# A change to a kernel

A Trainium2 kernel in raw Bass. Each change is traced through the code before it is run; then its result is given, and at the end why.

## The inputs

From the reference program:

~~~python
D_MODEL = 1024
BATCH = 1
SEQ = 1024
DEPTH = 1
CHUNK = 64
S5_WIDTH = 512
S5_GROUP = 16
S5_GROUPS = S5_WIDTH // S5_GROUP
S5_STATE = 64
CONV_WIDTH = 512
CONV_K = 3
ATTN_HEADS = 8
HEAD_DIM = 64
ATTN_WIDTH = ATTN_HEADS * HEAD_DIM
Q_BLOCK = 128
N_BRANCH = 3
MIX_WIDTH = S5_WIDTH + CONV_WIDTH + ATTN_WIDTH
D_FF = 4 * D_MODEL
IN_WIDTH = S5_WIDTH + 3 * CONV_WIDTH + 3 * ATTN_WIDTH + ATTN_HEADS + N_BRANCH * D_MODEL
EPS = 1e-6
NEG_INF = -1e30
N_HEADS = 4
MIX_W = N_HEADS * HEAD_DIM
N_BRANCH_2 = 4
ATT_LEFT_CHUNKS = 8
ATT_BAND = (ATT_LEFT_CHUNKS + 1) * CHUNK
REL_MAX = 256
REL_SIZE = REL_MAX + CHUNK
NEG_BIG = -1e30
HG_BLOCK = 16
LOG_FLOOR = 1e-30
GM_BLOCK = 128
GM_GROUPS = N_HEADS
GM_GROUP_W = MIX_W // GM_GROUPS
CONV_W = 4
LRU_C = 8.0
FFN_HIDDEN = ((8 * D_MODEL // 3 + 255) // 256) * 256
IN_SIZES = [MIX_W] * 11 + [N_BRANCH_2 * D_MODEL]
IN_COLS = sum(IN_SIZES)
_first_inputs = second_inputs
_narrow_inputs = second_inputs
def setup_inputs(seed=0):
    out = dict(first_inputs(seed))
    for name, value in second_inputs(seed + 1).items():
        if name != "x":
            out[name + "_2"] = value
    return out
def setup_inputs(seed=0):
    import zlib
    import numpy as np
    out = dict(_drawn_inputs(seed))
    spreads = {}
    factors = {'b_gate': 8.0,
     's5_a_re': 8.0,
     's5_b_re': 3.307,
     's5_b_im': 3.329,
     's5_c_re': 3.293,
     's5_c_im': 3.295}
    for name, (base, spread) in spreads.items():
        noise = np.random.default_rng([zlib.crc32(name.encode()), seed]).standard_normal(out[name].shape)
        drawn = base * np.exp(spread * noise) if base else spread * noise
        out[name] = __import__('jax').numpy.asarray(drawn.astype(out[name].dtype))
    for name, factor in factors.items():
        out[name] = (out[name] * factor).astype(out[name].dtype)
    return out
~~~

## The kernel

This version passes the check below. Parts that the changes do not touch are left out, as marked.

~~~python
import math
from contextlib import ExitStack, contextmanager
import numpy as np
import concourse.bass as bass
from concourse import mybir
from concourse.alu_op_type import AluOpType as ALU
P = 128
L = 1024
D = 1024
KT = D // P
HALF = 512
HD = 64
EPS = 1e-6
S5_G, S5_P, S5_H = 32, 64, 16
PAIRS = S5_G // 2
T = 8
CH = L // T
FOX_HEADS = 8
FF1 = 4096
# ... lines 20 to 22 left out
HID2 = 2816
# ... lines 24 to 33 left out
AQ, AK, AV, BQ, BF, BI, BG, CU, CV, DX, DG, GATE2 = 0, 2, 4, 6, 8, 10, 12, 14, 16, 18, 20, 22
# ... lines 35 to 46 left out
class Lane:
    def __init__(self, engine, sem, start):
        self.engine, self.sem = engine, sem
        self.n = start
        self.here = self.per = 0
        self.unit = 1
        COUNTERS.append(self)
        engine.sem_inc(sem, start)
    def after(self, *marks):
        for m in marks:
            if m is not None:
                self.engine.wait_ge(m[0], m[1])
        return self.engine
    def then(self, *marks):
        return self.after((self.sem, self.n), *marks)
    def mark(self, instruction):
        instruction.then_inc(self.sem, self.unit)
        self.n = self.n + self.unit
        self.here += self.unit
        return (self.sem, self.n)
    def last(self):
        return (self.sem, self.n)
    def turn_ago(self, mark):
        return (self.sem, mark[1] - self.per)
class Count(Lane):
    def __init__(self, sem, unit=16):
        self.sem, self.unit = sem, unit
        COUNTERS.append(self)
        self.n = self.here = self.per = 0
@contextmanager
def loop(nc, turns, per):
    start = {c: c.n for c in per}
    fixed = {c: c.n for c in COUNTERS if c not in per}
    with nc.Fori(0, turns) as i:
# ... lines 81 to 83 left out
        assert all(c.here == per[c] for c in per), [(c.sem.name, c.here) for c in per]
        assert all(c.n is fixed[c] for c in fixed), [c.sem.name for c in fixed if c.n is not fixed[c]]
    for c in per:
        c.n, c.per = start[c] + turns * per[c], 0
def build(nc, t, out):
    COUNTERS.clear()
    with ExitStack() as ctx:
        _build(nc, ctx, t, out)
def _build(nc, ctx, t, out):
    def sb(at, name, shape, dt=F32, line=LINE):
        fill = -(-(-nc.sbuf_base // 32) * 32) % line // 4
# ... lines 95 to 100 stand in the diff
        return nc.dram_tensor(name, shape, F32, kind="Internal").ap()
    proj1, proj2 = scratch("proj1", (N1, P, L)), scratch("proj2", (N2, P, L))
# ... lines 103 to 108 stand in the diff
    V = Lane(nc.vector, sem("vector"), 1024)
    A = Lane(nc.scalar, sem("scalar"), 1024)
    G = Lane(nc.gpsimd, sem("gpsimd"), 1024)
    PE = Lane(nc.tensor, sem("tensor"), 1024)
    load = Count(sem("load"))
    store = Count(sem("store"))
    loads = [Count(sem(f"load{n}")) for n in range(2)]
    stores = [Count(sem(f"store{n}")) for n in range(2)]
    outs = [Count(sem(f"out{n}")) for n in range(2)]
    x_in_sem = [Count(sem(f"x_in{n}")) for n in range(KT)]
    u_in = [Count(sem(f"u_in{n}")) for n in range(4)]
    s5_in = Count(sem("s5_in"))
    dl_in = Count(sem("dl_in"))
    lru_in = Count(sem("lru_in"))
    hg_in = [Count(sem(f"hg_in{n}")) for n in range(2)]
    glu_in = [Count(sem(f"glu_in{n}")) for n in range(2)]
    qk_in = Count(sem("qk_in"))
# ... lines 126 to 131 stand in the diff
        def __init__(self, tiles, n_tiles, points):
            self.tiles, self.n_tiles, self.points = tiles, n_tiles, points
            self.done = self.passed = 0
            self.base, self.ahead, self.aim = 0, 0.0, n_tiles
# ... lines 136 to 175 left out
    raw = sb(ctx, "w_raw", [P, 2, KT * P])
    whi = sb(ctx, "w_hi", [P, 2, KT * P], F32R)
    wlo = sb(ctx, "w_lo", [P, 2, KT * P], F32R)
    pair = [ctx.enter_context(nc.psum_tensor(f"pair{i}", [P, L], F32)) for i in range(2)]
    wide = ctx.enter_context(nc.psum_tensor("wide", [P, L], F32))
# ... lines 181 to 187 stand in the diff
    vec_ready = load.mark(SP.dma_start(vec[:], t["vec"]))
    G.mark(G.then().memset(ident[:], 0.0))
    G.mark(G.then().affine_select(out=ident[:], in_=ident[:], compare_op=ALU.not_equal, fill=1.0, base=0,
                                  pattern=[[-1, P]], channel_multiplier=1))
    G.mark(G.then().memset(causal[:], 0.0))
    G.mark(G.then().affine_select(out=causal[:], in_=causal[:], compare_op=ALU.is_ge, fill=-1e30, base=0,
                                  pattern=[[-1, P]], channel_multiplier=1))
    ones_ready = G.mark(G.then().memset(ones[:], 1.0))
    s_raw = [sem("raw0"), sem("raw1")]
    s_whi = sem("whi")
    s_split = sem("split")
    s_mm = sem("mm")
    for s, e in ((s_whi, nc.scalar), (s_split, nc.gpsimd), (s_mm, nc.tensor)):
        e.sem_inc(s, 2)
    used = {"units": 0, "blocks": 0}
    def split_unit(b, slot, fills, pieces=1):
        nc.scalar.wait_ge(s_raw[slot], 16 * fills)
        nc.scalar.wait_ge(s_mm, b + 1)
        nc.scalar.copy(whi[:, slot, :], raw[:, slot, :]).then_inc(s_whi, 1)
        nc.gpsimd.wait_ge(s_whi, b + 3)
        n = KT * P // pieces
        for at in range(0, KT * P, n):
            last = nc.gpsimd.tensor_tensor(wlo[:, slot, at:at + n], raw[:, slot, at:at + n],
                                           whi[:, slot, at:at + n].bitcast(F32), ALU.subtract)
        last.then_inc(s_split, 1)
    def fetch_unit(b, slot):
        if not (isinstance(b, int) and b < 2):
            SP.wait_ge(s_split, b + 1)
        SP.dma_start(raw[:, slot, :], t["stream"][b]).then_inc(s_raw[slot], 16)
    for n in range(2):
        fetch_unit(n, n)
# ... lines 219 to 225 stand in the diff
            reads, out_pair = pair_read[at], pair[at]
            for k in range(tiles):
                n = o * tiles + k if packed else 8 * o + k
# ... lines 229 to 237 stand in the diff
                hi, lo = rhs(o, k)
                w_hi, w_lo = (x[:, slot, w * P:(w + 1) * P] for x in (whi, wlo))
                for n_pass, (wt, a) in enumerate(((w_hi, hi), (w_hi, lo), (w_lo, hi))):
                    for h in range(2):
                        last = nc.tensor.matmul(out_pair[:, h * HALF:(h + 1) * HALF], wt, a[:, h * HALF:(h + 1) * HALF],
                                                start=k == 0 and n_pass == 0, stop=k == tiles - 1 and n_pass == 2)
                if w == 7 or (not packed and k == tiles - 1):
                    last.then_inc(s_mm, 1)
# ... lines 246 to 252 left out
    def stage(turns, per_turn, n_out, tiles, rhs, evict, per=None, ahead=False):
        if ahead:
            b = used["units"] + 1
            split_unit(b, b % 2, b // 2 + 1)
        if turns == 1:
            for _ in products(0, used["units"], per_turn, n_out, tiles, rhs, evict):
                pass
        else:
            assert per_turn % 2 == 0 and n_out % 2 == 0
            per = dict(per or {})
            per.update({c: n_out // 2 for c in pair_read})
            with loop(nc, turns, per) as i:
                for _ in products(i, used["units"], per_turn, n_out, tiles, rhs, evict, ahead):
                    pass
        advance(turns * per_turn, turns * n_out)
    def advance(units, blocks):
        used["units"] += units
        used["blocks"] += blocks
    pair_read = [Count(sem(f"pair_read{n}"), 1) for n in range(2)]
    for c in pair_read:
        nc.vector.sem_inc(c.sem, 1)
        c.n = 1
    def act_rhs(o, k):
# ... lines 276 to 291 left out
    def spread_inv_sqrt(rstd, scale, mark, g=1, rows=False, between=None):
        t_ = tok[:, 0:L // P * g]
# ... lines 294 to 315 left out
    class TwoBlocks:
        def __init__(self, tiles, rhs, split=False, final=False, called=False):
# ... lines 318 to 322 left out
        def tile(self, o, h, k):
# ... lines 324 to 332 left out
            if k == 0 and h == 0:
                nc.tensor.wait_ge(s_split, b + 3)
# ... lines 335 to 340 left out
            if k == self.tiles - 1:
                if h == 0:
                    self.ready[o, h] = PE.mark(last)
                else:
                    last.then_inc(s_mm, 1)
# ... lines 346 to 365 left out
    def half_root(n, ps, scale, mark, rows=None):
# ... lines 367 to 383 left out
    def bridge(tail, tail_evict, y, squares, x, x_ready, sq, gain, out_dram, next_gain, head=None, head_evict=None,
               last_square=None):
# ... lines 386 to 403 left out
        added, split, done = {}, {}, {0: [], 1: []}
# ... lines 405 to 482 left out
    def last_of(last, y, sq, mark):
        last.extend([sq, A.mark(A.after(mark, G.last()).activation(sq, y, ACT.Square))])
    def square_sum(y, sq, squares, mark):
        a = A.mark(A.after(mark, G.last()).activation(sq, y, ACT.Square))
        G.mark(G.after(a).tensor_tensor(squares, squares, sq, ALU.add))
    def to_dram(dst, row, buf, n=2):
        def evict(i, o, psum, ready, read):
            slot = o % 2
            stored = outs[slot].last()
            done = read(V.after(ready, stored).tensor_tensor(buf[:, slot, :], psum[:], rs[:], ALU.mult))
            SP.wait_ge(*done)
            outs[slot].mark(SP.dma_start(dst[i * n + (row + o)], buf[:, slot, :]))
# ... lines 495 to 506 left out
    def transposes(dst, src, n, width, src_mark, rows=P, free=None, between=None, after=None):
        done = free
# ... lines 509 to 525 left out
    def short_conv(at, stored):
# ... lines 527 to 529 left out
        def fetch(i):
            for row in (X_, B_, C_):
                SP.wait_ge(*stored[row + i])
            if i:
                SP.wait_ge(*convolved[i - 1])
                SP.wait_ge(*stores[1].last())
# ... lines 536 to 560 left out
    def attention(heads, tiles, src, rows, stored, mixed, row0, head_bias, add_bias, name, beside, first_queue=nc.sync):
        entered, settled = [x.last() for x in (V, A, G, PE, load, store, *loads)], [x.last() for x in stores]
        for engine in (nc.vector, nc.scalar, nc.gpsimd, nc.sync):
            for m in entered:
                engine.wait_ge(*m)
        NT = L // P
        halves = src.rearrange("b (h p) n -> (b h) p n", h=2)
        with ExitStack() as at:
# ... lines 569 to 577 left out
            def fetch(h):
                queue = SP if h else first_queue
                if h:
                    SP.wait_ge(*split[h - 1])
# ... lines 582 to 718 left out
        loaded, diagonal, read, parts = {}, {}, {}, []
# ... lines 720 to 1183 left out
    def hgrn(constants, stored):
        NT = L // P
# ... lines 1186 to 1379 left out
    def gmlp_lru(ops, stored, freed):
        for engine in (nc.vector, nc.scalar, nc.gpsimd, SP):
            for s, n in freed:
                engine.wait_ge(s, n)
        for row in range(CU, GATE2):
            SP.wait_ge(*stored[row])
# ... lines 1386 to 1391 left out
    def gmlp(at, ops, x):
        NT = L // P
# ... lines 1394 to 1396 left out
        sq = vt[:].rearrange("p k n m -> p k (n m)")
# ... lines 1398 to 1449 left out
        for mark in freed:
# ... lines 1451 to 1462 left out
        convolved, read = [], None
# ... lines 1464 to 1482 left out
        for fn, dst in ((ACT.Tanh, la), (ACT.Exp, r)):
# ... lines 1484 to 1507 left out
    class Operands:
        def __init__(self, at, n_in, name):
            self.hi, self.lo = (sb(at, name + n, [P, n_in, L], F32R) for n in "hl")
# ... lines 1511 to 1516 left out
        def split_turned(self, n, at):
            src = self.hi[:, at, :].bitcast(F32).rearrange("p (j m) -> p m j", j=T)
            hi, lo = (x[:, n, :].rearrange("p (m j) -> p m j", j=T) for x in (self.hi, self.lo))
            a = A.mark(A.after(self.arrived[n]).copy(hi, src))
            self.ready[n] = V.mark(V.after(a).tensor_tensor(lo, src, hi.bitcast(F32), ALU.subtract))
        def split(self, first, end):
            for n in range(first, end):
                hi, lo = self.hi[:, n, :], self.lo[:, n, :]
# ... lines 1525 to 1530 left out
    def merge(ops, proj, gate_row, branches, gate_bias, gates, sums, parts, stored, rows_stored, late_splits):
        tiles = 12 // branches if branches == 3 else 2
        n_out = KT * branches
        fetched, opened, high = {}, {}, {}
# ... lines 1535 to 1548 left out
        def evict(i, o, psum, ready, read):
            block, br = o // branches, o % branches
            part, g, m = parts[br % 2], gates[br], sums[block % len(sums)]
            if o == 0:
                V.after(*rows_stored())
            if br == 0:
                done = read(V.then(ready, opened[o]).tensor_tensor(m, g, psum[:], ALU.mult))
            else:
                free = (G.sem, G.n - (branches == 4 and br > 1))
                done = read(V.then(ready, opened[o], free).tensor_tensor(part, g, psum[:], ALU.mult))
# ... lines 1559 to 1568 left out
            later = len(sums) > 1
# ... lines 1570 to 1579 left out
        stage(1, n_out * tiles // 8, n_out, tiles, rhs, evict)
        barrier()
        yield
    mixed_in = [Count(sem(f"mixed_in{n}")) for n in range(12)]
# ... lines 1584 to 1592 stand in the diff
        y, sq, squares = late.y, late.sq, late.squares
        G.mark(G.then().memset(squares[:], 0.0))
        merged = V.last()
        nc.tensor.wait_ge(V.sem, V.n - 2)
        x_ready = [x_in_sem[k].mark(SP.dma_start(late.hl[:, k, :].bitcast(F32), x_dram[k])) for k in range(KT)]
        def rhs(o, k):
            if o == 0 and k == KT - 1:
                PE.after(merged)
            return act_rhs(o, k)
        def evict(i, o, psum, ready, read):
            dst = y[:, bass.ds(i * 2 + o, 1), :].rearrange("p a n -> p (a n)")
            square_sum(dst, sq[:], squares[:], read(V.after(ready).tensor_copy(dst, psum[:])))
        def tail_evict(o, half, psum, ready, read):
            dst = y[:, 6 + o, half]
            a = read(A.after(ready).copy(dst, psum))
            if o and half.start:
                last_of(last_square, dst, sq[:, half], a)
            else:
                square_sum(dst, sq[:, half], squares[:, half], a)
        stage(3, 2, 2, KT, rhs, evict, per={A: 2, G: 2}, ahead=True)
# ... lines 1613 to 1698 stand in the diff
        def evict(o, half, psum, ready, read):
            v = read(V.after(ready).tensor_tensor(buf[:, o, half], psum, rs[:, half], ALU.mult))
            if half.start:
                SP.wait_ge(*v)
                outs[o].mark(SP.dma_start(dst[row + o], buf[:, o, :]))
        return evict
    x_in = t["x"]
    PE.after(ones_ready)
    with ExitStack() as at:
# ... lines 1708 to 1712 left out
        stored = {}
        def evict(i, o, psum, ready, read):
            row = rows[o]
            if U_ <= row < U_ + 4:
                evict_u(row - U_, o % 2, psum, ready, read)
            else:
                to_dram(proj1, row - o, buf)(i, o, psum, ready, read)
            stored[row] = outs[o % 2].last()
# ... lines 1721 to 1746 left out
        with Woven(products(0, used["units"], n, n, KT, act_rhs, evict), n * KT, 1) as w:
# ... lines 1748 to 1765 left out
            next(merging)
            ops.split(4, 8)
        advance(n, n)
        next(merging)
# ... lines 1770 to 1777 stand in the diff
        stored = {row: outs[row - AQ].last() for row in (AQ, AQ + 1)}
        rows = [AK, AV, AK + 1, AV + 1, *range(BQ, N2)]
        def evict(i, o, psum, ready, read):
            to_dram(proj2, rows[o] - o, buf)(i, o, psum, ready, read)
            stored[rows[o]] = outs[o % 2].last()
        with Woven(products(0, used["units"], 52, 52, KT, act_rhs, evict), 52 * KT, 1) as w:
# ... lines 1784 to 1795 left out
                            [(V.last(), A.last()), (), (), [s.last() for s in outs]], lambda: [s.last() for s in outs], {})
            next(merging)
        advance(52, 52)
# ... lines 1799 to 1806 stand in the diff
def _tiles(w):
    k, n = w.shape
    return w.reshape(k // P, P, n // P, P).transpose(2, 0, 1, 3)
# ... lines 1810 to 1815 stand in the diff
    f = np.pad(w_in[:, n_f:n_f + FOX_HEADS], ((0, 0), (0, P - FOX_HEADS)))
    w = _tiles(w_in[:, :n_f])
    conv = [w[row + n:row + n + 1] for n in range(4) for row in (X_, B_, C_)]
    parts = [_tiles(f), w[U_:U_ + 1], w[U_ + 2:X_], w[Q_:F_], *conv, _tiles(w_in[:, n_f + FOX_HEADS:])]
# ... lines 1820 to 1827 stand in the diff
    parts.append(_tiles(x["w_out_2"][0]))
# ... lines 1829 to 1837 stand in the diff
    def cols(v):
        return v.reshape(-1, P).T
    pairs = lambda v: v.reshape(PAIRS, P).T
# ... lines 1841 to 1852 left out
    def diagonal(blocks, n):
        m, k, _ = blocks.shape
# ... lines 1855 to 1889 left out
~~~

## The check

Each version is built for the chip and then run in the instruction-level simulator with its race detector on. The run must end, and the outputs must be finite and agree with the reference within bounds. A version can fail by a data race, a semaphore race, a deadlock, NaN or inf, wrong values, a read of memory that it has not written, or a refusal by the build. The simulator fills memory that was never written with NaN and refuses most reads of bytes that still belong to an earlier tile.

## Change 1, to the kernel above

~~~diff
--- before.py
+++ after.py
@@ -95,6 +95,10 @@
         if 4 * math.prod(shape[1:]) >= line and fill:
             at.enter_context(nc.sbuf_tensor(name + "_fill", [P, fill], F32))
         return at.enter_context(nc.sbuf_tensor(name, shape, dt))
+    def twins(at, name, shape):
+        with ExitStack() as first:
+            plain = sb(first, name, shape)
+        return plain, sb(at, name + "_r", shape, F32R)
     def sem(name):
         return ctx.enter_context(nc.semaphore(name))
     def scratch(name, shape):
@@ -103,6 +107,8 @@
     mixed1 = scratch("mixed1", (12, P, L))
     mixed2 = scratch("mixed2", (8, P, L))
     x0, x1, x2, x3 = (scratch(n, (KT, P, L)) for n in ("x0", "x1", "x2", "x3"))
+    hidden1, hidden2 = scratch("hidden1", (FF1 // P, P, L)), scratch("hidden2", (HID2 // P, P, L))
+    sums1, sums2 = scratch("sums1", (FF1 // P // 2, P, 2, L)), scratch("sums2", (HID2 // P // 2, P, 2, L))
     fox_cum = scratch("fox_cum", (FOX_HEADS, L))
     fox_log = scratch("fox_log", (P, L * FOX_HEADS // P))
     s5_u = scratch("s5_u", (4 * P, T, CH))
@@ -126,6 +132,9 @@
     v_in = Count(sem("v_in"))
     x0_out = Count(sem("x0_out"))
     bias_load = [Count(sem(f"bias{n}")) for n in range(2)]
+    hid_out = [Count(sem(f"hid_out{n}")) for n in range(2)]
+    hid_sum = Count(sem("hid_sum"))
+    hid_in = [[Count(sem(f"hid_in{m}{n}")) for n in range(KT)] for m in range(2)]
     SP = nc.sync
     background = []
     class Woven:
@@ -181,7 +190,7 @@
     bank = [ctx.enter_context(nc.psum_tensor(f"bank{i}", [P, HALF], F32)) for i in (6, 7)]
     act_hi = sb(ctx, "act_hi", [P, KT, L], F32R)
     act_lo = sb(ctx, "act_lo", [P, KT, L], F32R)
-    rs = sb(ctx, "rs", [P, L])
+    rs, rs_r = twins(ctx, "rs", [P, L])
     def col(name, i):
         at = VEC[name][0]
         return vec[:, at + i:at + i + 1]
@@ -219,7 +228,7 @@
     def first_split():
         split_unit(0, 0, 1)
         fetch_unit(2, 0)
-    def products(i, base, per_turn, n_out, tiles, rhs, evict, ahead=False):
+    def products(i, base, per_turn, n_out, tiles, rhs, evict, ahead=False, own=None):
         packed = n_out * tiles == 8 * per_turn
         for o in range(n_out):
             at = (used["blocks"] + o) % 2
@@ -229,9 +238,10 @@
                 w, slot = n % 8, (base + n // 8) % 2
                 b = i * per_turn + (base + n // 8)
                 if w == 0:
-                    if not ahead:
+                    if not ahead and (own is None or n // 8 + 1 < own):
                         split_unit(b + 1, 1 - slot, i * (per_turn // 2) + ((base + n // 8 + 1) // 2 + 1))
-                    fetch_unit(b + 3, 1 - slot)
+                    if own is None or n // 8 + 1 < own:
+                        fetch_unit(b + 3, 1 - slot)
                     nc.tensor.wait_ge(s_split, b + 3)
                 if k == 0:
                     nc.tensor.wait_ge(reads.sem, reads.n)
@@ -1584,9 +1594,11 @@
     gate_in = [Count(sem(f"gate_in{n}")) for n in range(4)]
     class Late:
         def __init__(self, at, name):
-            self.y, self.sq, self.squares = (sb(at, name + n, w) for n, w in (("y", [P, KT, L]), ("q", [P, L]), ("ss", [P, L])))
+            self.sq, self.sq_r = twins(at, name + "q", [P, L])
+            self.squares, self.squares_r = twins(at, name + "ss", [P, L])
             self.hh, self.hl = sb(at, name + "hh", [P, 8, L], F32R), sb(at, name + "hl", [P, 8, L], F32R)
-            self.x = sb(at, name + "v", [P, 2, L])
+            self.x, self.x_r = twins(at, name + "v", [P, 2, L])
+            self.y, self.y_r = twins(at, name + "y", [P, KT, L])
         def square_row(self, h, n):
             return (self.x[:, 0, 0:HALF], self.x[:, 0, HALF:L], self.sq[:, 0:HALF])[h + n]
     def mix_out(late, x_dram, gain, out_dram, next_gain, head_evict):
@@ -1613,86 +1625,470 @@
         last_square = []
         bridge(TwoBlocks(KT, act_rhs, split=True), tail_evict, y, squares, lambda k: late.hl[:, k, :].bitcast(F32), x_ready,
                late.square_row, gain, out_dram, next_gain, TwoBlocks(KT, act_rhs, called=True), head_evict, last_square)
-    def first_hidden(late, gated):
-        hh, hl, x = late.hh, late.hl, late.x
-        def done(hi, lo, src, mark):
-            a = A.mark(A.after(mark, *free).copy(hi, src))
-            V.mark(V.after(a, *free).tensor_tensor(lo, src, hi.bitcast(F32), ALU.subtract))
+    def hidden_out(late, hidden, o, index, mark):
+        SP.wait_ge(*mark)
+        return hid_out[o].mark(SP.dma_start(hidden[index], late.x[:, o, :]))
+    def first_hidden(late, hidden, gated):
+        x = late.x
         def relu2(o, half, psum, ready, read):
-            a = read(V.then(ready).tensor_tensor(x[:, o, half], psum, rs[:, half], ALU.mult))
-            v = V.mark(V.after(a).scalar_tensor_tensor(x[:, o, half], x[:, o, half], 0.0, x[:, o, half],
-                                                       ALU.max, ALU.mult))
-            done(hh[:, o, half], hl[:, o, half], x[:, o, half], v)
+            v = read(V.after(ready).scalar_tensor_tensor(x[:, o, half], psum, 0.0, rs[:, half], ALU.max, ALU.mult))
+            a = A.mark(A.after(v).activation(x[:, o, half], x[:, o, half], ACT.Square))
+            if half.start:
+                hidden_out(late, hidden, o, o, a)
         def swiglu(o, half, psum, ready, read):
-            v = read(V.then(ready).tensor_tensor(x[:, o, half], psum, rs[:, half], ALU.mult))
+            v = read(V.after(ready).tensor_tensor(x[:, o, half], psum, rs[:, half], ALU.mult))
             if o == 0:
                 A.mark(A.after(v).activation(x[:, 0, half], x[:, 0, half], ACT.Silu))
             else:
                 v = V.mark(V.after(v, A.last()).tensor_tensor(x[:, 1, half], x[:, 0, half], x[:, 1, half], ALU.mult))
-                done(hh[:, 0, half], hl[:, 0, half], x[:, 1, half], v)
-        free = ()
+                if half.start:
+                    hidden_out(late, hidden, 1, 0, v)
         return swiglu if gated else relu2
-    def mlp(late, x_dram, gain, out_dram, next_gain, groups, gated, head_evict=None):
-        acc, sq, squares, hh, hl, x = late.y, late.sq, late.squares, late.hh, late.hl, late.x
+    def mlp(late, x_dram, gain, out_dram, next_gain, act_gain, hidden, sums, groups, gated, head_evict=None):
+        sq, squares, hh, hl, x, y = late.sq, late.squares, late.hh, late.hl, late.x, late.y
+        H0, H1 = slice(0, HALF), slice(HALF, L)
+        pairs_in_all = sum(groups) if gated else sum(groups) // 2
+        pairs = pairs_in_all - 2
+        base = used["units"]
         V.after(*(s.last() for s in stores))
-        G.mark(G.after(PE.last()).memset(squares[:], 0.0))
-        def hidden_done(index, s, mark):
-            hi, lo = (h[:, bass.ds(index, 1), :].rearrange("p a n -> p (a n)") for h in (hh, hl))
-            a = A.mark(A.after(mark).copy(hi, x[:, s, :]))
-            V.mark(V.after(a).tensor_tensor(lo, x[:, s, :], hi.bitcast(F32), ALU.subtract))
+        A.after(*(s.last() for s in stores))
+        stored = {}
         def evict_relu2(i, o, psum, ready, read):
-            s = o % 2
-            a = read(V.then(ready).tensor_tensor(x[:, s, :], psum[:], rs[:], ALU.mult))
-            v = V.mark(V.after(a).scalar_tensor_tensor(x[:, s, :], x[:, s, :], 0.0, x[:, s, :],
-                                                       ALU.max, ALU.mult))
-            hidden_done(i * 2 + o, s, v)
+            v = read(V.after(ready, hid_out[o].last()).scalar_tensor_tensor(x[:, o, :], psum[:], 0.0, rs[:],
+                                                                            ALU.max, ALU.mult))
+            a = A.mark(A.after(v).activation(x[:, o, :], x[:, o, :], ACT.Square))
+            hidden_out(late, hidden, o, 2 + o, a)
         def evict_swiglu(i, o, psum, ready, read):
-            v = read(V.then(ready).tensor_tensor(x[:, o, :], psum[:], rs[:], ALU.mult))
+            v = read(V.after(ready, hid_out[1].last()).tensor_tensor(x[:, o, :], psum[:], rs[:], ALU.mult))
             if o == 0:
                 A.mark(A.after(v).activation(x[:, 0, :], x[:, 0, :], ACT.Silu))
             else:
                 v = V.mark(V.after(v, A.last()).tensor_tensor(x[:, 1, :], x[:, 0, :], x[:, 1, :], ALU.mult))
-                hidden_done(i, 1, v)
-        for n, tiles in enumerate(groups):
-            turns, hidden = (tiles, evict_swiglu) if gated else (tiles // 2, evict_relu2)
-            per = {A: 2, V: 2 if gated else 4}
-            final = n == len(groups) - 1
-            if n == 0:
-                stage(turns - 1, 2, 2, KT, act_rhs, lambda i, *a: hidden(i + 1, *a), per=per)
+                hidden_out(late, hidden, 1, 1, v)
+        T2, T1, T4, T3 = range(4)
+        roles = ((0, H0), (T3,), (T2,), (1, H0), (T1,), (T4,), (1, H1), (0, H1))
+        def operand(of, r, k):
+            if len(r) == 1:
+                return of[:, 2 * r[0] + k // 2, k % 2 * HALF:(k % 2 + 1) * HALF]
+            return of[:, 4 * r[0] + k, r[1]]
+        def two_tiles(of, r, j, n):
+            if len(r) == 1:
+                return of[:, 2 * r[0] + j, 0:n * HALF].rearrange("p (m c) -> p m c", c=HALF)
+            return of[:, 4 * r[0] + 2 * j:4 * r[0] + 2 * j + n, r[1]]
+        def side(of, r):
+            return (act_hi, act_lo)[of] if len(r) == 2 else (hh, hl)[of]
+        t_src = {T1: lambda k: y[:, k, H1], T2: lambda k: y[:, k, H0],
+                 T3: lambda k: y[:, k + 4, H1], T4: lambda k: y[:, k + 4, H0]}
+        scaled_at, summed_at, b_ready = {}, {}, {}
+        def scale_row(k):
+            scaled_at[k] = A.mark(A.after(V.last()).activation(y[:, k, :], y[:, k, :], ACT.Copy, scale=col(act_gain, k)))
+        def differences(k):
+            y0, y1 = y[:, k, :], y[:, k + 4, :]
+            summed_at[T3, k] = V.mark(V.after(scaled_at[k]).scalar_tensor_tensor(
+                y1[:, H1], y1[:, H1], col(act_gain, k + 4), y0[:, H1], ALU.mult, ALU.subtract))
+            summed_at[T1, k] = V.mark(nc.vector.tensor_tensor(y0[:, H1], y0[:, H1], y0[:, H0], ALU.subtract))
+            summed_at[T2, k] = V.mark(V.then().tensor_tensor(y0[:, H0], y0[:, H0], y1[:, H1], ALU.add))
+        def fourth(k):
+            y0, y1 = y[:, k, :], y[:, k + 4, :]
+            summed_at[T4, k] = V.mark(V.after(summed_at[T2, k]).scalar_tensor_tensor(
+                y1[:, H0], y1[:, H0], col(act_gain, k + 4), y0[:, H0], ALU.mult, ALU.subtract))
+        def t_high(i, k):
+            return A.mark(A.after(summed_at[i, k]).copy(operand(hh, (i,), k), t_src[i](k)))
+        def t_low(i, k, high):
+            b_ready[i, k] = V.mark(V.after(high).tensor_tensor(operand(hl, (i,), k), t_src[i](k),
+                                                               operand(hh, (i,), k).bitcast(F32), ALU.subtract))
+        first = base + 2
+        n_groups = len(groups)
+        total = pairs + 4 * n_groups - 1
+        last = total - 1
+        first_m = [sum(groups[:g]) // 2 for g in range(n_groups)]
+        a, b, c, d = (pair[at][:, half] for at in range(2) for half in (H0, H1))
+        w_free, sums_of, high_of, weights, done = {}, {}, {}, {}, {}
+        def group_of(q):
+            return (q - pairs) // 4
+        def tiles_of(q):
+            return 4 if q < pairs else groups[group_of(q)] // 2
+        def ring(q, p):
+            w = tiles_of(q) * P
+            if p > 2:
+                slot, at = (first + (p > 4)) % 2, (p - 3) % 2 * HALF
+                return whi[:, slot, at:at + w], wlo[:, slot, at:at + w]
+            if q == 0 and p == 2:
+                return late.y_r[:, 4, H1], late.y_r[:, 5, H1]
+            if q == 0:
+                row = (late.sq_r, late.squares_r)[p]
+            elif q < pairs:
+                row = late.y_r[:, (0, 1, 5)[p], :]
+            elif p < 2:
+                row = late.x_r[:, p, :]
             else:
-                stage(turns, 2, 2, KT, act_rhs, hidden, per=per)
-            hidden_last = V.last()
-            nc.tensor.wait_ge(V.sem, V.n - 2)
-            if final:
-                SP.wait_ge(s_mm, used["units"] + 2)
-                x_ready = [x_in_sem[k].mark(SP.dma_start(act_lo[:, k, :].bitcast(F32), x_dram[k])) for k in range(KT)]
-            def evict(i, o, psum, ready, read, n=n, final=final):
-                dst = acc[:, bass.ds(i * 2 + o, 1), :].rearrange("p a n -> p (a n)")
-                if n == 0:
-                    done = read(V.after(ready).tensor_copy(dst, psum[:]))
+                row = late.y_r[:, 5, :] if q == pairs else rs_r
+            return row[:, 0:w], row[:, HALF:HALF + w]
+        def temporary(q, n):
+            w = tiles_of(q) * P
+            if q == 0:
+                return y[:, 6 + n, HALF:HALF + w]
+            row = y[:, 4, :] if q <= pairs else sq
+            return row[:, n * HALF:n * HALF + w]
+        def place_free(q, p):
+            if q == 0:
+                if p < 2:
+                    return bridge_done
+                if p == 2:
+                    return [b_ready[T3, 0], b_ready[T3, 1]]
+                return [(s_mm, first + (1 if p < 5 else 2))]
+            if q == 1 and p < 3:
+                return [b_ready[T2, 1], b_ready[T1, 1], b_ready[T4, 1], done[0, 2]]
+            if q == pairs and p < 2:
+                return [x_read[0], done[q - 1, p]]
+            if q == pairs + 1 and p == 2:
+                return [rs_read[0], done[q - 1, 2]]
+            return [done[q - 1, p]]
+        def quarters(q):
+            u, w = first + 2 * q, tiles_of(q) * P
+            r0, r1 = raw[:, u % 2, :], raw[:, (u + 1) % 2, :]
+            return r0[:, 0:w], r0[:, w:2 * w], r1[:, 0:w], r1[:, w:2 * w]
+        def raw_here(engine, q):
+            for n in range(2):
+                u = first + 2 * q + n
+                engine.wait_ge(s_raw[u % 2], 16 * (u // 2 + 1))
+        def w_sum(q, p):
+            a11, a12, a21, a22 = quarters(q)
+            s1, s2 = temporary(q, 0), temporary(q, 1)
+            if p == 1:
+                raw_here(nc.vector, q)
+                V.after(*([weights[q - 1, 2], done[q - 1, 2]] if q else bridge_done))
+                m = V.then().tensor_tensor(s2, a11, a21, ALU.subtract)
+            elif p == 4:
+                V.after(weights[q - 1, 6] if q else None)
+                m = V.then().tensor_tensor(s1, a21, a22, ALU.add)
+            elif p == 2:
+                m = V.then(weights[q, 1]).tensor_tensor(s2, s1, a11, ALU.subtract)
+            else:
+                m = V.then(weights[q, 4]).tensor_tensor(s1, a12, s2, ALU.subtract)
+            sums_of[q, p] = V.mark(m)
+        def w_source(q, p):
+            a11, a12, a21, a22 = quarters(q)
+            return {0: a11, 3: a12, 5: a22, 4: temporary(q, 0), 6: temporary(q, 0)}.get(p, temporary(q, 1))
+        def w_high(q, p):
+            if p == 0:
+                raw_here(nc.scalar, q)
+            A.after(*place_free(q, p), sums_of.get((q, p)))
+            high_of[q, p] = A.mark(nc.scalar.copy(ring(q, p)[0], w_source(q, p)))
+        def w_low(q, p):
+            hi, lo = ring(q, p)
+            G.after(high_of[q, p])
+            weights[q, p] = G.mark(nc.gpsimd.tensor_tensor(lo, w_source(q, p), hi.bitcast(F32), ALU.subtract))
+        def w_fetch(q):
+            G.then(sums_of[q, 6])
+            nc.gpsimd.sem_inc(s_split, 2)
+            nc.scalar.sem_inc(s_whi, 2)
+            for n in range(2):
+                u = first + 2 * q + n
+                fetch_unit(u + 2, u % 2)
+        def weights_at(q, step):
+            if step == 2:
+                w_high(q, 0)
+                w_low(q, 0)
+                w_sum(q, 1)
+                w_high(q, 1)
+                w_low(q, 1)
+            elif step == 3:
+                w_high(q, 3)
+                w_low(q, 3)
+            elif step == 4:
+                w_sum(q, 4)
+                w_sum(q, 2)
+                w_high(q, 4)
+                w_low(q, 4)
+                w_high(q, 2)
+                w_low(q, 2)
+            elif step == 5:
+                w_high(q, 5)
+                w_low(q, 5)
+            elif step == 6:
+                w_sum(q, 6)
+                w_high(q, 6)
+                w_low(q, 6)
+                w_fetch(q)
+        second = products(0, base, 2, 2, KT, act_rhs, evict_swiglu if gated else evict_relu2, own=2)
+        next(second)
+        for k in range(4):
+            scale_row(k)
+        high = {}
+        for k in range(4):
+            differences(k)
+            high[T3, k] = t_high(T3, k)
+        bridge_done = [PE.last(), G.last(), A.last()]
+        for k in range(4):
+            t_low(T3, k, high[T3, k])
+        w_high(0, 0)
+        w_low(0, 0)
+        w_sum(0, 1)
+        w_high(0, 1)
+        w_low(0, 1)
+        for k in range(4):
+            high[T2, k] = t_high(T2, k)
+        for _ in range(KT):
+            next(second)
+        for k in range(4):
+            t_low(T2, k, high[T2, k])
+        w_sum(0, 4)
+        w_sum(0, 2)
+        w_high(0, 2)
+        w_low(0, 2)
+        w_high(0, 3)
+        w_low(0, 3)
+        w_high(0, 4)
+        w_low(0, 4)
+        for k in range(4):
+            high[T1, k] = t_high(T1, k)
+        for _ in second:
+            pass
+        advance(2, 2)
+        w_sum(0, 6)
+        for k in range(4):
+            t_low(T1, k, high[T1, k])
+        w_high(0, 5)
+        w_low(0, 5)
+        w_high(0, 6)
+        w_low(0, 6)
+        w_fetch(0)
+        for k in range(4):
+            fourth(k)
+            high[T4, k] = t_high(T4, k)
+            if k:
+                t_low(T4, k - 1, high[T4, k - 1])
+        t_low(T4, 3, high[T4, 3])
+        entered = {0: pair_read[0].last(), 1: pair_read[1].last(), 2: pair_read[0].last()}
+        a_to_b, b_to_c, a_read, c_mid, c_read, d_mid, d_read, b_read = ({} for _ in range(8))
+        t7, tu = squares[:, H0], squares[:, H1]
+        x_read, rs_read = [None], [None]
+        def product(q, p):
+            at = (a, d, b, a, c, d, c)[p]
+            hi, lo = ring(q, p)
+            PE.after(weights[q, p])
+            if p == 0:
+                PE.after(a_read[q - 1] if q else entered[0])
+            elif p == 1:
+                PE.after(d_read[q - 1] if q else entered[1])
+            elif p in (2, 3):
+                PE.after(a_to_b[q])
+            elif p == 4:
+                PE.after(b_to_c[q])
+            elif p == 5:
+                PE.after(d_mid[q])
+            else:
+                PE.after(c_mid[q])
+            r = roles[p]
+            n = tiles_of(q)
+            for k in range(n):
+                if q == 0 and len(r) == 1:
+                    PE.after(b_ready[r[0], k])
+                if q >= pairs and (q - pairs) % 4 == 0 and k % 2 == 0:
+                    PE.after(role_ready[group_of(q), p, k // 2])
+                w_hi, w_lo = (w[:, k * P:(k + 1) * P] for w in (hi, lo))
+                b_hi, b_lo = operand(side(0, r), r, k), operand(side(1, r), r, k)
+                for n_pass, (wt, act) in enumerate(((w_hi, b_hi), (w_hi, b_lo), (w_lo, b_hi))):
+                    mm = nc.tensor.matmul(at, wt, act, start=k == 0 and n_pass == 0 and p < 2,
+                                          stop=k == n - 1 and n_pass == 2, skip_group_check=True)
+            if p in (4, 6):
+                mm.then_inc(s_mm, 1)
+                done[q, p] = (s_mm, first + 2 * q + (3 if p == 4 else 4))
+            else:
+                done[q, p] = PE.mark(mm)
+        def seeds(q, p):
+            if p == 0:
+                a_to_b[q] = A.mark(A.after(done[q, 0], b_read[q - 1] if q else entered[2]).copy(b, a))
+            elif p == 2:
+                b_to_c[q] = A.mark(A.after(done[q, 2], c_read[q - 1] if q else entered[1]).copy(c, b))
+        def scaled_into(to, psum, part):
+            if gated:
+                return V.mark(nc.vector.tensor_tensor(to, psum, rs[:, part], ALU.mult))
+            return V.mark(nc.vector.scalar_tensor_tensor(to, psum, 0.0, rs[:, part], ALU.max, ALU.mult))
+        def out_row(o, n, row, mark):
+            SP.wait_ge(*mark)
+            stored[n] = hid_out[o].mark(SP.dma_start(hidden[n], row))
+        def rows_of(q):
+            return (sq[:], y[:, 2 + q % 2, :]) if gated else (y[:, 2, :], y[:, 3, :])
+        later = {}
+        def inner(q, p):
+            x0, x1 = rows_of(q)
+            at = q % 2 if gated else 1
+            if p == 1:
+                d_mid[q] = A.mark(A.after(done[q, 1], d_read.get(q - 1)).copy(t7, d))
+            elif p == 2:
+                b_read[q] = A.mark(nc.scalar.copy(tu, b))
+            elif p == 3:
+                V.after(done[q, 3], None if gated else hid_out[0].last())
+                a_read[q] = scaled_into(x0[:, H0], a, H0)
+            elif p == 4:
+                V.after(done[q, 4], d_mid[q], hid_out[at].last())
+                c_mid[q] = V.mark(nc.vector.tensor_tensor(x1[:, H1], t7, c, ALU.add))
+            elif p == 5:
+                d_read[q] = V.mark(V.after(done[q, 5], b_read[q]).tensor_tensor(x1[:, H0], tu, d, ALU.add))
+                V.then()
+                m = scaled_into(x1, x1, slice(0, L))
+                if not gated:
+                    m = A.mark(A.after(m).activation(x1, x1, ACT.Square))
+                    out_row(1, 2 * q + 5, x1, m)
+            elif p == 6:
+                V.after(done[q, 6])
+                c_read[q] = scaled_into(x0[:, H1], c, H1)
+                rs_read[0] = c_read[q]
+                m = A.mark(A.after(c_read[q]).activation(x0, x0, ACT.Silu if gated else ACT.Square))
+                if not gated:
+                    out_row(0, 2 * q + 4, x0, m)
+                later[q] = m
+        def finish(q):
+            x0, x1 = rows_of(q)
+            if not gated:
+                V.after(later[q])
+                half_sums_of(q + 2, x0, x1)
+                return
+            m = V.mark(V.after(later[q]).tensor_tensor(x1, x0, x1, ALU.mult))
+            out_row(q % 2, q + 2, x1, m)
+            if q % 2:
+                V.then()
+                half_sums_of((q + 2) // 2, y[:, 2, :], x1)
+        sum_stored = {}
+        def half_sums_of(m, even, odd):
+            def to(i):
+                return y[:, 6 + i // 2, i % 2 * HALF:(i % 2 + 1) * HALF]
+            V.after(hid_sum.last())
+            V.mark(nc.vector.tensor_tensor(to(T3), odd[:, H1], even[:, H1], ALU.subtract))
+            V.mark(nc.vector.tensor_tensor(to(T1), even[:, H1], even[:, H0], ALU.subtract))
+            V.mark(V.then().tensor_tensor(to(T2), even[:, H0], to(T3), ALU.add))
+            v = V.mark(V.then().tensor_tensor(to(T4), odd[:, H0], to(T2), ALU.subtract))
+            SP.wait_ge(*v)
+            sum_stored[m] = hid_sum.mark(SP.dma_start(sums[m], y[:, 6:8, :]))
+            return v
+        early = [0] if gated else [0, 1]
+        first_stored = [s.last() for s in hid_out]
+        early_in = {}
+        def early_load(m):
+            for s in first_stored:
+                SP.wait_ge(*s)
+            if x_read[0]:
+                SP.wait_ge(*x_read[0])
+            early_in[m] = [hid_in[n][0].mark(SP.dma_start(x[:, n, :], hidden[2 * m + n])) for n in range(2)]
+        def early_sums(m):
+            V.after(*early_in[m])
+            x_read[0] = half_sums_of(m, x[:, 0, :], x[:, 1, :])
+        def outer(q, p):
+            g, i = group_of(q), (q - pairs) % 4
+            r0, r1 = y[:, 2 * i, :], y[:, 2 * i + 1, :]
+            def into(dst, psum, n, fresh):
+                V.after(done[q, n])
+                if fresh and g == 0:
+                    return V.mark(nc.vector.tensor_copy(dst, psum))
+                return V.mark(V.then().tensor_tensor(dst, dst, psum, ALU.add))
+            if p == 1:
+                if g == 0 and i == 1:
+                    V.after(*(s.last() for s in hid_out))
+                if g == 0 and i == 3:
+                    V.after(hid_sum.last())
+                d_mid[q] = into(r1[:, H1], d, 1, True)
+            elif p == 2:
+                b_read[q] = into(r1[:, H0], b, 2, True)
+            elif p == 3:
+                a_read[q] = into(r0[:, H0], a, 3, True)
+            elif p == 4:
+                c_mid[q] = into(r1[:, H1], c, 4, False)
+            elif p == 5:
+                d_read[q] = into(r1[:, H0], d, 5, False)
+                if g == n_groups - 1:
+                    squared(r1, d_read[q])
+            elif p == 6:
+                c_read[q] = into(r0[:, H1], c, 6, True)
+                if g == n_groups - 1:
+                    squared(r0, c_read[q])
+        squared_at = []
+        def squared(row, mark):
+            m = A.mark(A.after(mark, *squared_at[-1:]).activation(wide[:], row, ACT.Square))
+            squared_at.append(V.mark(V.after(m).tensor_tensor(squares[:], squares[:], wide[:], ALU.add)))
+        here, role_ready = {}, {}
+        def load_role(g, n, mark):
+            r, kt = roles[n], groups[g] // 2
+            SP.wait_ge(*mark)
+            for j in range(2):
+                m, count = first_m[g] + 2 * j, min(2, kt - 2 * j)
+                to = two_tiles(side(1, r), r, j, count).bitcast(F32)
+                if len(r) == 1:
+                    SP.wait_ge(*sum_stored[m + count - 1])
+                    src = sums[m:m + count, :, r[0] // 2, r[0] % 2 * HALF:(r[0] % 2 + 1) * HALF]
                 else:
-                    done = read(V.after(ready).tensor_tensor(dst, dst, psum[:], ALU.add))
-                if final:
-                    square_sum(dst, sq[:], squares[:], done)
-            def tail_evict(o, half, psum, ready, read):
-                dst = acc[:, 6 + o, half]
-                v = read(V.after(ready).tensor_tensor(dst, dst, psum, ALU.add))
-                if o and half.start:
-                    last_of(last_square, dst, sq[:, half], v)
+                    for t_ in range(2 * m + r[0], 2 * (m + count) + r[0], 2):
+                        SP.wait_ge(*(stored[t_] if t_ in stored else first_stored[1 if gated else t_ % 2]))
+                    src = hidden.rearrange("(m s) p l -> m s p l", s=2)[m:m + count, r[0], :, r[1]]
+                here[g, n, j] = hid_in[j][n].mark(SP.dma_start(to, src.rearrange("m p c -> p m c")))
+        def split_role(g, n):
+            r, kt = roles[n], groups[g] // 2
+            for j in range(2):
+                count = min(2, kt - 2 * j)
+                hi, lo = (two_tiles(side(of, r), r, j, count) for of in range(2))
+                m = A.mark(A.after(here[g, n, j]).copy(hi, lo.bitcast(F32)))
+                on = G if j and n % 2 == 0 else V
+                role_ready[g, n, j] = on.mark(on.after(m).tensor_tensor(lo, lo.bitcast(F32), hi.bitcast(F32), ALU.subtract))
+        x_ready = {}
+        after = used["units"] + 2 * total
+        next_group = {pairs - 1 + 4 * g: g for g in range(n_groups)}
+        for q in range(total):
+            changing = next_group.get(q)
+            opened = next_group.get(q - 1)
+            for p in range(7):
+                product(q, p)
+                seeds(q, p)
+                (inner if q < pairs else outer)(q, p)
+                if p == 1 and 0 < q <= pairs:
+                    finish(q - 1)
+                if q < len(early) and p in (2, 4):
+                    (early_load if p == 2 else early_sums)(early[q])
+                if changing is not None:
+                    load_role(changing, p, done[q, p])
+                    if p > 2:
+                        split_role(changing, p - 3)
+                if opened is not None and p < 3:
+                    split_role(opened, p + 4)
+                if opened == n_groups - 1 and p in (0, 4):
+                    if p == 0:
+                        load_role(opened, 7, done[q, 0])
+                    else:
+                        split_role(opened, 7)
+                if q == pairs and p == 2:
+                    G.mark(G.after(V.last(), A.last()).memset(squares[:], 0.0))
+                if q < last:
+                    weights_at(q + 1, p)
                 else:
-                    square_sum(dst, sq[:, half], squares[:, half], v)
-            def hidden_rhs(o, k, last=hidden_last, tiles=tiles):
-                if o == 0 and k == tiles - 1:
-                    PE.after(last)
-                return hh[:, k, :], hl[:, k, :]
-            stage(3 if final else 4, 2, 2, tiles, hidden_rhs, evict, per={A: 2, G: 2} if final else None,
-                  ahead=final)
-            if not final:
-                for e in (nc.scalar, nc.vector):
-                    e.wait_ge(s_mm, used["units"] + 2)
+                    if len(roles[p]) == 1:
+                        SP.wait_ge(*done[q, p])
+                        for k in (2 * roles[p][0], 2 * roles[p][0] + 1):
+                            x_ready[k] = x_in_sem[k].mark(SP.dma_start(hl[:, k, :].bitcast(F32), x_dram[k]))
+                    if p == 5:
+                        split_unit(after, after % 2, after // 2 + 1)
+                        fetch_unit(after + 2, after % 2)
+        split_unit(after + 1, 1 - after % 2, (after + 1) // 2 + 1)
+        advance(2 * total, 2 * total)
+        PE.after(a_read[last], b_read[last], c_read[last], d_read[last])
+        A.after(done[last, 6])
+        V.after(done[last, 6])
+        kt = groups[-1] // 2
+        def tail_rhs(o, k):
+            row = k if k < kt else 4 + k - kt
+            if o == 0:
+                for n in ((0, 7) if k < kt else (3, 6)):
+                    PE.after(role_ready[n_groups - 1, n, (row % 4) // 2])
+            return act_hi[:, row, :], act_lo[:, row, :]
+        def tail_evict(o, half, psum, ready, read):
+            dst = y[:, 6 + o, half]
+            v = read(V.after(ready).tensor_tensor(dst, dst, psum, ALU.add))
+            if o and half.start:
+                last_of(last_square, dst, sq[:, half], v)
+            else:
+                square_sum(dst, sq[:, half], squares[:, half], v)
         last_square = []
-        tail = TwoBlocks(tiles, hidden_rhs, split=True, final=not next_gain)
-        bridge(tail, tail_evict, acc, squares, lambda k: act_lo[:, k, :].bitcast(F32), x_ready,
+        tail = TwoBlocks(2 * kt, tail_rhs, split=True, final=not next_gain)
+        bridge(tail, tail_evict, y, squares, lambda k: hl[:, k, :].bitcast(F32), x_ready,
                late.square_row, gain, out_dram, next_gain,
                TwoBlocks(KT, act_rhs, called=True) if next_gain else None, head_evict, last_square)
     def first_rows(dst, row, buf):
@@ -1770,8 +2166,9 @@
     with ExitStack() as at:
         late = Late(at, "f1")
         SP.wait_ge(*x0_out.last())
-        mix_out(late, x0, "g_post_mix", x1, "g_pre_mlp", first_hidden(late, False))
-        mlp(late, x1, "g_post_mlp", x2, "norm_mix_pre", (8, 8, 8, 8), False, first_rows(proj2, AQ, late.x))
+        mix_out(late, x0, "g_post_mix", x1, "g_pre_mlp", first_hidden(late, hidden1, False))
+        mlp(late, x1, "g_post_mlp", x2, "norm_mix_pre", "g_pre_mlp", hidden1, sums1, (8, 8, 8, 8), False,
+            first_rows(proj2, AQ, late.x))
         barrier()
     with ExitStack() as at:
         buf = sb(at, "p2", [P, 2, L])
@@ -1799,8 +2196,8 @@
         next(merging)
     with ExitStack() as at:
         late = Late(at, "f2")
-        mix_out(late, x2, "norm_mix_post", x3, "norm_ffn_pre", first_hidden(late, True))
-        mlp(late, x3, "norm_ffn_post", out, None, (8, 8, 6), True)
+        mix_out(late, x2, "norm_mix_post", x3, "norm_ffn_pre", first_hidden(late, hidden2, True))
+        mlp(late, x3, "norm_ffn_post", out, None, "norm_ffn_pre", hidden2, sums2, (8, 8, 6), True)
     for s, n in ((0, (used["units"] + 2) // 2), (1, (used["units"] + 1) // 2)):
         SP.wait_ge(s_raw[s], 16 * n)
     barrier()
@@ -1810,6 +2207,8 @@
 def _units(tiles):
     n = tiles.shape[0] // 8
     return tiles.reshape(n, 8, P, P).transpose(0, 2, 1, 3).reshape(n, P, 8 * P)
+def _halves(tiles):
+    return np.concatenate([tiles[:, 0::2], tiles[:, 1::2]], 1)
 def _stream(x):
     w_in = x["w_in"][0]
     n_f = F_ * P
@@ -1820,8 +2219,7 @@
     wb = _tiles(x["w_branch"][0])
     parts += [wb, _tiles(x["w_out"][0])]
     w1, w2 = _tiles(x["w_ff1"][0]), _tiles(x["w_ff2"][0])
-    for g in range(4):
-        parts += [w1[8 * g:8 * g + 8], w2[:, 8 * g:8 * g + 8]]
+    parts += [w1, *(_halves(w2[:, 8 * g:8 * g + 8]) for g in range(4))]
     w = _tiles(x["w_in_2"][0])
     parts += [w[:AK], *(w[row + n:row + n + 1] for n in range(2) for row in (AK, AV)), w[BQ:]]
     parts.append(_tiles(x["w_branch_2"][0].reshape(D, D)))
@@ -1829,9 +2227,10 @@
     w1, w2 = _tiles(x["w_ffn_in_2"][0]), _tiles(x["w_ffn_out_2"][0])
     n = HID2 // P
     w1 = np.stack([w1[:n], w1[n:]], 1)
+    parts.append(w1)
     for g in (0, 8, 16):
         m = min(8, n - g)
-        parts += [w1[g:g + m], np.pad(w2[:, g:g + m], ((0, 0), (0, 8 - m), (0, 0), (0, 0)))]
+        parts.append(np.pad(_halves(w2[:, g:g + m]), ((0, 0), (0, 8 - m), (0, 0), (0, 0))))
     tiles = np.concatenate([p.reshape(-1, P, P) for p in parts] + [np.zeros((8, P, P), np.float32)])
     return _units(tiles)
 def _lay_out(x):
~~~

### Trace

1. The diff in order:
   - `twins` makes two names (F32, F32R) for one address.
   - New DRAM `hidden*`, `sums*`. New counts `hid_out`, `hid_sum`, `hid_in[2][8]`.
   - `rs` gains `rs_r`. `products` gains `own`. `Late` uses twins for sq, squares, x and y.
   - `first_hidden` now stores hidden rows to DRAM.
   - `mlp` becomes a seven-product scheme over banks a, b (pair0) and c, d (pair1). Weight pieces go in spare rows, and the operands in hh/hl/act are reloaded per group.
   - The weight stream is reordered, with `_halves` on the second matrix.

2. Algebra. p0 gives a=A11·B11. p1 gives d=(A11−A21)(B22−B12). p2 adds S2·T2 onto b, seeded from a. p3 adds A12·B21 to a (C11). p4 adds S1·T1 onto c, seeded from b, and p6 adds S4·B22 (C12). The stored T4 is `y1*gain - y0`, which is B21−T2, so p5 makes d = P7−A22(T2−B21). `x1[H1]=t7+c` is C22 and `x1[H0]=tu+d` is C21. `half_sums_of` forms the same four T blocks. `_halves` puts even tiles before odd ones, matching `r[0]` as the s index of `(m s)`. For groups of 6, w=384, and 2w=768 lies ahead of the padding. All of it agrees.

3. Seeded banks. Only p0 and p1 use start. Do b and c accumulate onto ScalarE data? By the Trainium skill's PSUM page, ScalarE writes leave the bits alone and a start clears only its own bank. Bits in b and c were set by the full-width matmuls of `second`. Starts touch a and d only, so b and c keep set bits.

4. Semaphores. Let first=base+2. `own=2` splits base+1 and fetches base+3 only. Then s_split=base+4=first+2 and s_mm=first+2. `w_fetch(0)` adds 2, giving first+4. The fetches wait for first+3 and first+4. `done[0,4]` is first+3 and `done[0,6]` is first+4, matching the two s_mm increments. At the end after=first+2·total, and s_whi is after+2. `split_unit(after)` waits for s_mm≥after+1, reached at p4 of the last q, and G waits for s_whi≥after+3. The next split needs after+2, reached at p6. Fetches have reached after+2. Counts close.

5. Raw slots: could `fetch_unit` overwrite a slot still being read? Before the increment, G waits on itself and on `sums_of[q,6]`. Every A read is awaited by a G low, and V's sums precede sum 6.

6. Weight places at q=0. sq_r and squares_r wait for the bridge's PE, G and A marks. y_r[4] and y_r[5] in H1 wait for T3 lows 0 and 1, and T4 uses only the H0 halves. The whi slots wait for s_mm first+1 and first+2, the ends of units base and base+1. At q=1 rows 0, 1 and 5 wait for T2, T1, T4 and done[0,2]. The temporary y[4,H1] waits for weights[0,2] and done[0,2]. No overlap.

7. `early_sums(0)` at q=0, p=4 writes y[6,H1], the temporary that `w_low(0,6)` reads on G. V's wait for weights[0,6] comes only later, in `w_sum(1,4)`. Is there a race? V waits for `early_in[0]`. Those loads stand on SP behind `fetch_unit(first+2)`, which waits for the s_split increment made after G completes piece 6. The chain orders the write.

8. Inner reads. d_mid and b_read are on A. `nc.scalar.copy(tu,b)` follows a wait for done[q,2]. tu's earlier reader is covered by d_read[q-1]. The PE waits a_to_b, b_to_c, d_mid and c_mid before rewriting each bank. Rows y[2] and y[3] wait for hid_out, and y[6:8] for hid_sum. In gated form, x0=sq is read in `finish(q-1)` at p1, ahead of the p3 write on V.

9. Change to outer. At q=pairs the pieces move to x_r, guarded by x_read. At pairs+1, rs_r waits for rs_read=c_read[pairs-1], the last use of rs. Row y[1] is rewritten after done[pairs,1]. Rows 2 and 3 wait for the stores at i=1, and 6 and 7 at i=3. `squared` writes wide on A, with A and V alternating. The squares memset waits for V and A. V later waits on G weights issued after it.

10. Outer bank b at p=2: `copy(c, b)` runs on A and `into(r1[:, H0], b, 2, True)` on V, each after done[q,2], and nothing orders the two reads. The Trainium skill's PSUM page says two engines reading one bank and quadrant at the same time collide on hardware. These are two reads, so no memory order is broken. Whether the detector counts reads against reads as a bank conflict is not settled by the printed lines.

11. Group reload. For n=0..6 `load_role(g,n)` waits for done[q,n]. The sources wait for the stored rows and for `sum_stored[m+count-1]`. In the ungated form early sums run in order 0, 2, 1, 3, so waiting for entry 1 covers 0 and entry 3 covers 2. Splits n=0..3 are issued at changing p=3..6, and n=4..6 at opened p=0..2, before products 4..6. Role 7 is loaded for the tail only, and `tail_rhs` waits for 0, 7, 3 and 6. For six tiles j=1 has count 1, and k=2 reads row 2r+1, half 0, as written. x_dram loads go into hl rows 2r and 2r+1 after the product that last read them.

12. First-hidden reads rs with `V.after(ready)` rather than `then`. Bridge lines are left out. `first_rows`, passing in the same bridge head with buf=late.x, reads rs under the same wait alone, so rs and x are already settled there.

13. Legality. VectorE has one PSUM input in every new op. G touches only SBUF. F32R operands are written under F32R names by A, G or V. Twins add no bytes; the plain name outlives its own scope, but the second allocation starts at the same base with the same fill.

14. Weighing. Arithmetic, counts, slot reuse and DMA order close. The riskiest write is the early sum over y[6,H1], closed by the SP fetch behind s_split. The remaining doubts are the concurrent reads of b and the left-out bridge lines. A pass is the likelier forecast.

Verdict before the run: it passes the check (chance of passing: 72 in 100).

### Result

The version failed with a data race.

~~~text
PsumBankConflict: PSUM bank conflict (core 0): Activation READ(pair0) and the earlier DVE READ(pair0) both use PSUM bank 1, partitions 0-31, and nothing orders them: the earlier instruction is DVE instruction #986 and engine Activation is only synchronized with DVE instructions through #977.
Prior Instruction I-12609 : DVE TensorCopy wait:S[tensor]>=1367 out=[dt.float32@f1y_set+1024:[[8192, 128], [1, 512]]] in=[dt.float32@pair0_set+512:[[1024, 128], [1, 512]]]  update:S[vector]++1
Current Instruction I-12607 : ACT TensorCopy wait:S[vector]>=1908 out=[dt.float32@pair1_set:[[1024, 128], [1, 512]]] in=[dt.float32@pair0_set+512:[[1024, 128], [1, 512]]]  update:S[scalar]++1
~~~

## Trying a fix

Step 10 found it. I-12607 on Activation is `copy(c, b)` in `seeds`; I-12609 on DVE is the `tensor_copy` of `b` into `r1[:, H0]`, `f1y_set+1024`. `b` is pair0's bank 1. The DVE read must wait for `b_to_c[q]`, already marked when `outer` runs.

~~~diff
--- before.py
+++ after.py
@@ -1991,4 +1991,5 @@
                 d_mid[q] = into(r1[:, H1], d, 1, True)
             elif p == 2:
+                V.after(b_to_c[q])
                 b_read[q] = into(r1[:, H0], b, 2, True)
             elif p == 3:
~~~

Every outer turn now reads `b` on Activation first and on DVE second. The copy's own waits, `done[q, 2]` and `c_read[q - 1]`, are both issued earlier, so no cycle arises and no count changes. The other bank readers are already ordered: `inner` reads `b` on Activation alone, and `a_to_b` precedes product 3. The risk left is a later fault in the group reloads, the use of `wide` before the bridge, or the gated form, none of which this run reached. Chance of passing: 68 in 100.

The patched version passed the check.

The run confirms that ordering the two reads of `b` clears the conflict and that the rest of the program passes this check; it was not run on a chip. The patch cures the fault and gives up only the overlap of those reads. The forecast's "none of which this run reached" is false for the group reloads: `product` at q=pairs already waits for `role_ready[0, p, ...]`, filled by `load_role` and `split_role`.

## Why change 1 failed

Two engines may not use one PSUM bank and quadrant together, reads against reads included: the Trainium skill's PSUM page gives the rule. Before the change each finished block in `mlp` was read from PSUM by VectorE alone, through `evict`, so there was no read on another engine to order against it. On a chip an overlap raises `PSUM_COLLISION` and colliding reads return wrong data, according to that page; this kernel was not run there.

The trace in hindsight. Step 10 found the exact pair and then discounted it. It argued "These are two reads, so no memory order is broken" and left open whether the detector counts them.

Both statements hold as far as they go: no data dependency is broken, and the failure list of the check names a data race without spelling out a PSUM bank conflict. The fault lies in the weight given to them. The PSUM page that the step cites measured ScalarE-read with VectorE-read as a collision on every execute when the streams overlapped. That was available before the run and was reason to count the unordered pair as a fault.

Step 14 then forecast a pass with this read still open. Step 8 covered only the `inner` reads, where the seed copy of `b` and `b_read[q]` are both on ScalarE; it did not contrast them with `outer`, where `b_read[q]` moves to VectorE and that same-engine order is lost. The patched version supplies that order with one wait.

To carry over. When two different engines access one PSUM bank and quadrant, look for a wait, or a chain of waits, that orders the one access after the other, even where both are reads. That each waits for the same matmul is not enough; here the seed copy on ScalarE and the result read on VectorE did just that.
